# A change to a kernel

A Trainium2 kernel in raw Bass. Each change is traced through the code before it is run; then its result is given, and at the end why.

## The inputs

From the reference program:

~~~python
D_MODEL = 1024
BATCH = 1
SEQ = 512
DEPTH = 2
GRID_W = 64
CTX_LEN = 256
N_MIXERS = 2
N_CONV_LAYERS = (DEPTH + 1) // 2
N_ATTN_LAYERS = DEPTH // 2
CONV_WIDTH = 31
HEAD_DIM = 64
N_HEADS = D_MODEL // HEAD_DIM
N_KV_HEADS = N_HEADS // 4
GQA_GROUP = N_HEADS // N_KV_HEADS
QKV_DIM = (N_HEADS + 2 * N_KV_HEADS) * HEAD_DIM
WINDOW = 128
BLOCK = 128
ROPE_BASE = 10000.0
D_FF = 2816
FFN_CONV_WIDTH = 3
EPS = 1e-6
NEG = -1e30
DEPTH_2 = 1
MIX_WIDTH = D_MODEL
ATTN_HEADS = 6
ATTN_KV_HEADS = 2
ATTN_GROUP = ATTN_HEADS // ATTN_KV_HEADS
ATTN_WIDTH = ATTN_HEADS * HEAD_DIM
ATTN_KV_WIDTH = ATTN_KV_HEADS * HEAD_DIM
BLOCK_Q = 128
N_BUCKETS = 32
MAX_EXACT = N_BUCKETS // 2
MAX_DISTANCE = WINDOW
RWKV_HEADS = 6
RWKV_HEAD_DIM = 64
RWKV_WIDTH = RWKV_HEADS * RWKV_HEAD_DIM
D_DECAY_LORA = 32
D_AAA_LORA = 32
D_MV_LORA = 16
D_GATE_LORA = 64
RWKV_SHIFT_COLS = 3 * RWKV_WIDTH + D_DECAY_LORA + D_AAA_LORA + D_GATE_LORA
MEM_TOKENS = 256
MEM_HEADS = 4
CONV_WIDTH_2 = 3
def setup_inputs(seed=0):
    out = dict(first_inputs(seed))
    for name, value in second_inputs(seed + 1).items():
        if name != "x":
            out[name + "_2"] = value
    return out
def setup_inputs(seed=0):
    import zlib
    import numpy as np
    out = dict(_drawn_inputs(seed))
    spreads = {}
    factors = {'norm1_g': 3.09,
     'conv_b_pw1': 8.0,
     'conv_b_dw': 4.605,
     'conv_ln_g': 2.749,
     'conv_ln_b': 7.936,
     'conv_b_pw2': 4.519,
     'attn_sink': 64.0,
     'ffn_b_dw': 4.151,
     'attn_q_norm_2': 5.678,
     'attn_k_norm_2': 5.225,
     'attn_sinks_2': 41.488,
     'rwkv_w2_2': 8.394,
     'rwkv_k_k_2': 26.946,
     'rwkv_ln_b_2': 33.91,
     'mem_norm_g_2': 6.989,
     'mem_q_norm_2': 8.0,
     'mem_k_norm_2': 8.0,
     'conv_b_2': 11.91,
     'rel_bias_2': 4.381,
     'rwkv_a2_2': 3.026,
     'rwkv_k_a_2': 4.545,
     'rwkv_ln_w_2': 6.387,
     'ffn_norm_g_2': 2.743}
    for name, (base, spread) in spreads.items():
        noise = np.random.default_rng([zlib.crc32(name.encode()), seed]).standard_normal(out[name].shape)
        drawn = base * np.exp(spread * noise) if base else spread * noise
        out[name] = jnp.asarray(drawn.astype(out[name].dtype))
    for name, factor in factors.items():
        out[name] = (out[name] * factor).astype(out[name].dtype)
    return out
~~~

## The kernel

This version passes the check below. Parts that the changes do not touch are left out, as marked.

~~~python
from contextlib import ExitStack
import concourse.bass as bass
from concourse import mybir
import numpy as np
P = 128
D = 1024
KD = D // P
SEQ = 512
CTX = 256
TOK = SEQ + CTX
DFF = 2816
FT = DFF // P
HALF = FT // 2
HD = 64
# ... lines 15 to 20 left out
KAPPA = float(np.exp(-0.5))
NEG = -1e30
F32 = mybir.dt.float32
F32R = mybir.dt.float32r
U32 = mybir.dt.uint32
ALU = mybir.AluOpType
# ... lines 27 to 32 stand in the diff
    ("c", 8), ("c_ctx", 8), ("ada_b", 96), ("norm1_g", 16), ("norm2_g", 16), ("final_g", 8),
    ("conv_b_pw1", 16), ("conv_w_dw", 8 * TAPS), ("conv_b_dw", 8), ("conv_ln_g", 8), ("conv_ln_b", 8),
    ("conv_b_pw2", 8), ("ffn_w_dw", 2 * 3 * 2 * FT), ("ffn_b_dw", 2 * 2 * FT),
    ("mix_norm_g_2", 8), ("mem_norm_g_2", 8), ("ffn_norm_g_2", 8), ("conv_w_2", 3 * 2 * FT),
# ... lines 37 to 68 left out
def constants():
# ... lines 70 to 84 left out
    inv = np.float32(10000.0) ** (-np.arange(n_freq, dtype=np.float32) / np.float32(n_freq))
    pos = np.arange(SEQ)
    row, col = (pos // 64).astype(np.float32), (pos % 64).astype(np.float32)
    ang = np.concatenate([row[None] * inv[:, None], col[None] * inv[:, None]], 0).astype(np.float32)
    cos, sin = np.tile(np.cos(ang), (4, 1)), np.tile(np.sin(ang), (4, 1))
    q, k = np.arange(P)[:, None], np.arange(P)[None]
    before = np.where(k >= q, 0.0, NEG).astype(np.float32)
    after = np.where(k <= q, 0.0, NEG).astype(np.float32)
    first = np.concatenate([rot, low, high, cos, sin, before, after], 1)
    anti = eye[:, ::-1].copy()
# ... lines 95 to 105 stand in the diff
    inside = (dist >= 0) & (dist < 128)
    dd = np.clip(dist, 0, 127)
    large = 16 + (np.log(np.maximum(dd, 1).astype(np.float32) / np.float32(16)) / np.float32(np.log(128 / 16))
                  * np.float32(16)).astype(np.int32)
    bucket = np.where(dd < 16, dd, np.minimum(large, 31))
    hot = np.zeros((P, 384), np.float32)
# ... lines 112 to 115 left out
class Program:
    def __init__(self, nc, ctx, A):
# ... lines 118 to 198 left out
        def nxt(name, shape, dt=F32):
            nonlocal o
            t = at(name, o, shape, dt)
            o += int(np.prod(shape)) * 4
            return t
# ... lines 204 to 229 left out
        self.k2_hi = nxt("k2_hi", [2, SEQ], F32R)
        self.fr2 = nxt("fr2", [2 * P], F32R)
        assert o <= r_g + 2 * 640 * 4
        o = r_g + 2 * 640 * 4
        self.pj_r = at("pj_r", o, [17, SEQ], F32R)
# ... lines 235 to 241 stand in the diff
        self.w0b = nxt("w0b", [384])
        r_av = o
        self.av = nxt("av", [3, SEQ])
        assert o <= r_g + 2 * HALF * TOK * 4, o - r_g
        o = r_av
        self.hot = nxt("hot", [384])
        self.rr = nxt("rr", [384])
        self.relb = nxt("relb", [8])
        self.tz = at("tz", r_s + 13312, [6, 2 * P])
        o = r_s
        self.sig = nxt("sig", [4, 384])
        self.ex = nxt("ex", [3, SEQ])
        self.dd = nxt("dd", [2, SEQ])
        self.hq = nxt("hq", [2, SEQ])
        o = r_s
        self.m4 = nxt("m4", [2, 6, 512])
# ... lines 258 to 265 stand in the diff
        o = r_mkv
        self.x0 = nxt("x0", [384])
# ... lines 268 to 274 stand in the diff
        self.ps = ctx.enter_context(nc.psum_tensor("ps", [P, 4096], F32))
    def sem(self, name, counting=True):
        return self.ctx.enter_context(self.nc.semaphore(name))
    def pair(self, n, lo=0, hi=TOK):
        return self.ps[:, n * 1024 + lo:n * 1024 + hi]
# ... lines 280 to 297 left out
def build_in(nc, ctx, A, out, stop):
    M = Program(nc, ctx, A)
    sem = M.sem
    ident, ones, head1 = M.kb[:, 0:P], M.kb[:, P:2 * P], M.kb[:, 2 * P:3 * P]
# ... lines 302 to 445 left out
    def high(act, name, it, u):
# ... lines 447 to 457 left out
        act.activation(M.w_hi[:, slot, 0:K * P], M.raw[:, slot, 0:K * P], ACT.Copy).then_inc(hi_ready, 1)
# ... lines 459 to 469 left out
    def tile_products(pe, name, u, t0, tn, k):
        K, q0 = ROWS_OF[name], Q0[name]
        slot, pair = (q0 + u) % 2, PW1_PAIR[u] if name == "pw1" else (q0 + u) % 4
        hi, lo = moved(name)
# ... lines 474 to 488 left out
        for n, (t0, tn) in enumerate(segs):
# ... lines 490 to 496 left out
        for step in range(KD + LAG):
# ... lines 498 to 531 left out
    def start_sp(sp):
# ... lines 533 to 551 left out
        sp.dma_start(M.sinks[:, 0:16], A["attn_sink"][0:1, :].to_broadcast([P, 16])).then_inc(s_cst, 16)
        sp.dma_start(M.sinks[:, 16:22], A["attn_sinks_2"][0:1, :].to_broadcast([P, 6])).then_inc(s_cst, 16)
# ... lines 554 to 558 left out
    def ada_first_load(eng, tiles):
        for n in tiles:
            eng.dma_start(M.ada_first[n], ada_src[:, 0, :, n * 256:(n + 1) * 256]).then_inc(s_ada[n], 16)
# ... lines 562 to 617 left out
    def start_act(act):
        for k in range(KD):
            act.wait_ge(start_t, done(k + 1))
            act.activation(M.h[:, k, :], M.pair(k % 3), ACT.Copy).then_inc(start_c, 1)
        for n, bank in enumerate(PRM_BANKS):
# ... lines 623 to 660 left out
    def group_act(act, g, layer, column):
# ... lines 662 to 665 left out
        act.activation(rows_, M.ps[:, mods_at(g):mods_at(g) + 256], ACT.Copy).then_inc(mod_rows, 1)
# ... lines 667 to 750 left out
    def norm_source(eng, name, k):
        if name == "ln":
            eng.wait_ge(cv_cent, done(k + 1))
            return M.cv[:, k, 0:TOK]
        if name == "n10":
            eng.wait_ge(start_c, done(k + 1))
        else:
            eng.wait_ge(h_ready, done(H[NORM_H[name]] - 8 + k + 1))
# ... lines 759 to 767 left out
        for t0, tn in (BOTH if w == TOK else LAT):
# ... lines 769 to 784 left out
    def add_square_dve(dve, name, k):
# ... lines 786 to 791 left out
        dve.tensor_tensor(M.n_t[:, 0, 0:w], M.n_sq[:, k % 2, 0:w], M.n_t[:, 0, 0:w], ALU.add).then_inc(sq_used, 1)
    def early_act(act, stream, m):
        if stream in EARLY and m:
            square_act(act, EARLY[stream], m - 1)
        if stream == "down11":
            if m < KD:
                act.wait_ge(mem_t, done(m + 1))
                act.activation(M.h[:, m, SEQ:TOK], M.pair(m % 4, SEQ, SEQ + CTX), ACT.Copy).then_inc(mem_ready, 1)
# ... lines 800 to 825 left out
    def parts_act(act, X, k):
        t0, t1 = X.cols
# ... lines 828 to 836 left out
        act.activation(X.hi[:, k, :], M.h[:, k, t0:t1], ACT.Identity, scale=X.gain(k), bias=0.0).then_inc(X.high, 1)
        if k >= 2:
            act.wait_ge(X.sum, done(k - 1))
        for n, g in enumerate(X.squares):
            dst = M.n_sq if k else M.n_t
            ins = act.activation(dst[:, n, t0:t1], M.h[:, k, t0:t1], ACT.Square, scale=g(k) if g else 1.0)
        ins.then_inc(X.sq, 1)
    def parts_dve(dve, X, k):
        t0, t1 = X.cols
        dve.wait_ge(X.high, done(k + 1))
        dve.scalar_tensor_tensor(out=X.lo[:, k, :], in0=M.h[:, k, t0:t1], scalar=X.gain(k),
                                 in1=X.hi[:, k, :].bitcast(F32), op0=ALU.mult, op1=ALU.subtract).then_inc(X.x, 1)
# ... lines 849 to 853 left out
        for n in range(len(X.squares)):
            ins = dve.tensor_tensor(M.n_t[:, n, t0:t1], M.n_sq[:, n, t0:t1], M.n_t[:, n, t0:t1], ALU.add)
        ins.then_inc(X.sum, 1)
# ... lines 857 to 883 left out
    def mix_stats_dve(dve):
# ... lines 885 to 887 left out
        dve.tensor_tensor(M.rt0[:, :], odd(3), M.rt0[:, :], ALU.add).then_inc(mix_t, 1)
# ... lines 889 to 901 left out
    def norm_act(act, name):
# ... lines 903 to 915 left out
        for k in range(KD):
# ... lines 917 to 923 left out
            for s, t0, t1 in norm_segs(name):
                scale, shift = scale_of(name, k, s)
                ins = act.activation(dst[:, t0:t1], M.n_t[:, k % 2, t0:t1], fn, scale=scale, bias=shift)
            act.drain()
            act.activation(M.x_hi[:, k, 0:w], M.n_y[:, k % 2, 0:w], ACT.Copy).then_inc(y_ready, 1)
# ... lines 929 to 948 left out
    def prime(eng, sems):
        for s_ in sems:
            eng.drain().then_inc(s_, LEAD)
# ... lines 952 to 984 left out
    M.rows_out_t = rows_out
# ... lines 986 to 990 left out
    DVE_TAPS = TAPS - PE_TAPS
    NEXT_AT = 18
    def pw1_dve(dve):
        q0 = Q0["pw1"]
        cw = COL["conv_w_dw"]
        def gated(j):
            dve.wait_ge(tile_done, done(q0 + 2 * j + 2))
            dve.wait_ge(gate_ready, done(j + 1))
            for t0, t1, at in ((0, SEQ, VLAT), (SEQ, TOK, VCTX)):
                ins = dve.scalar_tensor_tensor(out=M.vp[:, j, at:at + t1 - t0], in0=M.pair(j % 2, t0, t1),
                                               scalar=M.col("conv_b_pw1", j), in1=M.gate[:, j % 2, t0:t1],
                                               op0=ALU.add, op1=ALU.mult)
            ins.then_inc(v_ready, 1)
        dve.wait_ge(zero_ready, done(3))
        gated(0)
        for j in range(8):
            dve.wait_ge(v_ready, done(j + 1))
            dve.wait_ge(pe_taps, done(j + 1))
            for i in range(DVE_TAPS):
# ... lines 1010 to 1012 left out
                for n, (t0, t1, at) in enumerate(((0, SEQ, VLAT), (SEQ, TOK, VCTX))):
# ... lines 1014 to 1016 left out
                    step = 2 * (DVE_TAPS * j + i) + n
                    if i:
                        dve.wait_ge(tap_done, done(step - 1))
# ... lines 1020 to 1051 left out
        for t0, t1, half in ((0, 384, 0), (384, SEQ, 1), (SEQ, TOK, 1)):
# ... lines 1053 to 1055 left out
        for t0, tn in BOTH:
# ... lines 1057 to 1059 left out
    def diag_pool(pool, j):
        if j >= 2:
            pool.wait_ge(pe_taps, done(j - 1))
        for tap in range(PE_TAPS):
            c = COL["conv_w_dw"] + tap * 8 + j
            ins = pool.tensor_scalar(M.diag[j % 2][tap], ident, M.prm[:, c:c + 1], None, ALU.mult)
        ins.then_inc(diag_ready, 1)
    def cv_sum_pool(pool, j):
# ... lines 1068 to 1072 left out
        if j == 1:
            pool.tensor_tensor(M.cv_sum, halves(0), halves(1), ALU.add).then_inc(cv_sum, 1)
            return
        pool.wait_ge(cv_sum, done(j - 1))
        pool.tensor_tensor(M.cv_sum, M.cv_sum, halves(j), ALU.add).then_inc(cv_sum, 1)
# ... lines 1078 to 1086 left out
    def mean_dve(dve):
        pair = Q0["pw2"] % 4
        dve.wait_ge(mu_ready, done(1))
        for k in range(KD):
            dve.scalar_tensor_tensor(out=M.cv[:, k, :], in0=M.pair(pair), scalar=-1.0 / D, in1=M.cv[:, k, :],
                                     op0=ALU.mult, op1=ALU.add).then_inc(cv_cent, 1)
    def pw2_act(act):
        q0 = Q0["pw2"]
        for m in range(8):
            high(act, "pw2", m // 4, m % 4)
            act.wait_ge(tile_done, done(q0 + m + 1))
            for s, (t0, tn) in enumerate(BOTH):
                o = M.pair((q0 + m) % 4, t0, t0 + tn)
                ins = act.activation(o, o, ACT.Identity, scale=M.mods[:, 16 + m, s:s + 1],
                                     bias=M.b2g1[:, s, m:m + 1])
            ins.then_inc(f_res, 1)
            early_act(act, "pw2", m)
        early_act(act, "pw2", 8)
    def pw2_dve(dve):
        q0 = Q0["pw2"]
        for m in range(8):
            dve.wait_ge(f_res, done(m + 1))
            dve.tensor_tensor(M.h[:, m, :], M.pair((q0 + m) % 4), M.h[:, m, :], ALU.add).then_inc(evac, 1)
# ... lines 1110 to 1120 left out
    def up_act(act, b, hf, w):
# ... lines 1122 to 1124 left out
        for it, u in chunks(act, 2 * HALF):
# ... lines 1126 to 1135 left out
            for t, pr, dst in ((0, pa, M.f_a), (1, pb, M.f_b)):
                ins = act.activation(dst[:, slot, 0:w], M.pair(pr, 0, w), ACT.Identity,
                                     scale=ffn_cols(b, zero_tap, t, hf, j), bias=ffn_cols(b, None, t, hf, j))
            ins.then_inc(mid_ready, 1)
# ... lines 1140 to 1143 left out
            act.activation(g_hi[:, bass.ds(j, 1), 0:w], M.pair(pb, 0, w), ACT.Copy).then_inc(ghi_ready, 1)
    def up_dve(dve, b, hf, w):
# ... lines 1146 to 1149 left out
        for it, u in chunks(dve, 2 * HALF):
            if b == 2:
                o = M.pair((q0 + u) % 4, 0, w)
                dve.wait_ge(tile_done, done(q0 + 4 * it + u + 1))
                ins = dve.tensor_tensor(o, o, M.rt[:, :], ALU.mult)
                if u % 2:
                    ins.then_inc(scaled, 1)
# ... lines 1157 to 1162 left out
            for n, tap in enumerate(t for t in range(3) if SHIFTS[b][t]):
# ... lines 1164 to 1166 left out
                for t, pr, dst in ((0, pa, M.f_a), (1, pb, M.f_b)):
                    for t0, t1 in segs:
                        o0, o1 = (t0 - sh, t1) if sh < 0 else (t0, t1 - sh)
                        ins = dve.scalar_tensor_tensor(
# ... lines 1171 to 1173 left out
            ins.then_inc(taps_ready, 1)
# ... lines 1175 to 1239 left out
    def att_pe(pe, X):
# ... lines 1241 to 1248 left out
        def turn(u):
            x = X.units[u]
            pe.wait_ge(att_n, done(X.u0 + u + 1))
            for m, (k0, nk, _) in enumerate(x.parts):
                j = X.piece[u] + m
                if j >= 3:
                    eng, count = X.pieces[j - 3]
# ... lines 1256 to 1285 left out
    def bring_out(eng, copy, X, u, which, turned, brought):
        x, g = X.units[u], X.group_of[u]
        for m, (k0, nk, by) in enumerate(x.parts):
# ... lines 1289 to 1291 left out
            eng.wait_ge(turned, done(X.t0 + j + 1))
            if g >= 2:
                eng.wait_ge(att_o, done(X.g0 + g - 1))
# ... lines 1295 to 1297 left out
    def att_dve(dve, X):
# ... lines 1299 to 1312 left out
        def low(g):
            grp = X.groups[g]
            dve.wait_ge(att_h, done(X.g0 + g + 1))
            dve.tensor_tensor(grp.lo, grp.acc, grp.hi.bitcast(F32), ALU.subtract).then_inc(att_x, 1)
# ... lines 1317 to 1325 left out
    def att_act(act, X):
        n_u = len(X.units)
        def exps(u):
            x, b = X.units[u], u % 4
            act.wait_ge(att_m, done(X.u0 + u + 1))
            if u >= 3:
                act.wait_ge(att_t, done(X.t0 + X.turned[u - 3]))
# ... lines 1333 to 1337 left out
        def high_part(g):
            grp = X.groups[g]
            act.wait_ge(att_o, done(X.g0 + g + 1))
            act.activation(grp.hi, grp.acc, ACT.Copy).then_inc(att_h, 1)
# ... lines 1342 to 1353 left out
    def qkv_act(act):
        q0 = Q0["qkv"]
        def split(n):
            act.wait_ge(q_sum, done(n + 1))
            act.activation(M.q2[0:HD, n, 0, :], rope_ps(n)[0:HD, :], ACT.Copy)
            act.activation(M.q2[HD:P, n, 1, :], rope_ps(n)[HD:P, :], ACT.Copy).then_inc(q_hi, 1)
        for n in range(12):
# ... lines 1361 to 1363 left out
            if n < 8:
                if n >= 4:
                    act.wait_ge(q_sum, done(n - 3))
                act.activation(M.qs[:, n % 4, :], M.pair(pr, 0, SEQ), ACT.Copy).then_inc(evac, 1)
            else:
                dst = (M.k_ if n < 10 else M.v_)[:, n % 2, :]
                act.activation(dst, M.pair(pr), ACT.Copy).then_inc(evac, 1)
# ... lines 1371 to 1403 left out
    def qkv_dve(dve):
# ... lines 1405 to 1410 left out
        for n, x in enumerate(rope_tiles()):
# ... lines 1412 to 1416 left out
            if n < 8:
                dve.tensor_tensor(rope_ps(n), rope_ps(n), M.gate[:, n % 2, 0:SEQ], ALU.add).then_inc(q_sum, 1)
            else:
                dve.tensor_tensor(x, rope_ps(n), M.gate[:, n % 2, 0:SEQ], ALU.add).then_inc(rope_c, 1)
# ... lines 1421 to 1450 left out
    def prep_act(act):
        for g in range(4):
            act.wait_ge(turn_t, done(g + 1 + g // 2))
            act.activation(M.k_hi[:, g, :], M.pair(DUP_PAIR[g]), ACT.Copy).then_inc(turn_c, 1)
# ... lines 1455 to 1463 left out
    def groups1():
        eye_r, ones_r = M.fr[:, 0:P], M.fr[:, P:2 * P]
        before, after = M.fr[:, 2 * P:3 * P], M.fr[:, 3 * P:4 * P]
        out_ = []
        for g in range(4):
            for i in range(4):
                lo, hi = max(i - 1, 0), min(i + 1, 3)
                nb = (hi - lo + 1) * P
                nk = CTX + nb
                heads = []
# ... lines 1474 to 1510 left out
    def wo_dve(dve):
        q0 = Q0["wo"]
        for m in range(8):
            dve.wait_ge(tile_done, done(q0 + m + 1))
            o = M.h[:, m, 0:SEQ]
            dve.scalar_tensor_tensor(out=o, in0=M.pair((q0 + m) % 4, 0, SEQ), scalar=M.mods[:, 48 + 16 + m, 0:1],
                                     in1=o, op0=ALU.mult, op1=ALU.add).then_inc(evac, 1)
# ... lines 1518 to 1520 left out
    class Steps:
        def __init__(self, name, names):
            self.sem, self.names, self.next = sem(name), names, 0
        def after(self, eng, name):
            eng.wait_ge(self.sem, done(self.names.index(name) + 1))
        def mark(self, ins, name):
            assert self.names[self.next] == name, (self.names[self.next], name)
            self.next += 1
            ins.then_inc(self.sem, 1)
# ... lines 1530 to 1583 stand in the diff
        act.wait_ge(g_ready, done(4 * HALF))
        act.dma_start(M.ks[:, :], A["k_second"]).then_inc(s_k2, 16)
        act.dma_start(M.lw[0:32, :], A["rwkv_w2_2"][0]).then_inc(s_k2, 16)
        act.dma_start(M.lw[32:64, :], A["rwkv_a2_2"][0]).then_inc(s_k2, 16)
        act.dma_start(M.lw[64:128, :], A["rwkv_g2_2"][0]).then_inc(s_k2, 16)
        act.dma_start(M.w0b[:, :], A["rwkv_w0_2"][0:1, :].to_broadcast([P, 384])).then_inc(s_k2, 16)
# ... lines 1590 to 1643 left out
        V_S.mark(dve.scalar_tensor_tensor(out=x if i in (3, 6, 7) else odd(r, w), in0=x, scalar=M.col(gain),
                                          in1=odd(r, w), op0=ALU.mult, op1=ALU.mult), f"head{i}")
# ... lines 1646 to 1711 left out
    BIAS_BANK = (0, 1, 3)
    def w_in_act(act):
# ... lines 1714 to 1717 left out
        for p in range(17):
# ... lines 1719 to 1736 left out
            if p == 9:
                T_S.after(act, "mkd")
                for b in (0, 1):
                    ins = act.activation(M.x_hi[:, 2 * b:2 * b + 2, SEQ:TOK], halves(odd(b)), ACT.Copy)
# ... lines 1741 to 1746 left out
            if p == 12:
# ... lines 1748 to 1751 left out
                for g in (0, 1):
                    ins = act.activation(M.k2_hi[:, g, :], odd(g), ACT.Copy)
# ... lines 1754 to 1759 left out
            if p == 15:
                T_S.after(act, "bias")
                for n in range(3):
                    ins = act.activation(M.bias[:, 2 * n:2 * n + 2, :], halves(odd(BIAS_BANK[n])), ACT.Copy,
                                         scale=1.0 / SCALE)
                S_S.mark(ins, "bhi")
    def w_in_dve(dve):
# ... lines 1767 to 1781 left out
        for p in range(17):
# ... lines 1783 to 1801 left out
            if p == 10:
                S_S.after(dve, "mkhi")
                for b in (0, 1):
                    ins = dve.tensor_tensor(M.x_lo[:, 2 * b:2 * b + 2, SEQ:TOK], halves(odd(b)),
# ... lines 1806 to 1810 left out
            if p == 13:
                S_S.after(dve, "khi")
                for g in (0, 1):
                    ins = dve.tensor_tensor(M.k2_lo[g][:, :], odd(g), M.k2_hi[:, g, :].bitcast(F32), ALU.subtract)
                V_S.mark(ins, "klo")
            if p == 16:
                S_S.after(dve, "bhi")
                for n in range(3):
                    ins = dve.scalar_tensor_tensor(out=M.bias_lo[:, 2 * n:2 * n + 2, :], in0=halves(odd(BIAS_BANK[n])),
# ... lines 1820 to 1823 left out
    def groups2():
        out_ = []
        for i in range(4):
            lo = max(i - 1, 0)
            nb = (i - lo + 1) * P
            heads = []
# ... lines 1830 to 1855 left out
        for hh in range(4):
            rows_ = slice(HD * (hh % 2), HD * (hh % 2) + HD)
            heads = []
# ... lines 1859 to 1873 left out
    r_t = [M.pj[:, 5 + c, :] for c in C3]
    k_t = [M.pj[:, 8 + c, :] for c in C3]
# ... lines 1876 to 1878 left out
    kk_t = [M.pj[:, 3, :], M.pj[:, 4, :], M.pj[:, 15, :]]
    a_t = [M.av[:, c, :] for c in C3]
# ... lines 1881 to 1925 left out
    def rw_pre_act(act):
# ... lines 1927 to 1950 left out
        def exps(c):
# ... lines 1952 to 1954 left out
            for n in N4:
# ... lines 1956 to 1959 left out
                ins = act.activation(M.ex[:, 2, t], sums(c)[:, n, 0, :], ACT.Exp, scale=KAPPA, bias=minus)
# ... lines 1961 to 2009 left out
    def by_parity(hh):
        at = (6 + hh % 2) * 512 + (hh // 2) * HD
        return M.ps[:, at:at + HD]
    def bank(b, n=384, at=0):
        return M.ps[:, b * 512 + at:b * 512 + at + n]
    def heads(ap, h=3):
        return ap.rearrange("p (h x) -> p h x", h=h)
    def of_parity(ap, p):
        return ap.rearrange("p (c a x) -> p a c x", c=3, a=2)[:, p, :, :]
    STATE_AT = 256
# ... lines 2020 to 2065 stand in the diff
            if q_ == 0:
                if n:
                    V_S.after(pe, f"yn{n - 1}")
            else:
                S_S.after(pe, f"tok{q_ - 2}{n}" if q_ == 2 else f"yt{n - 1}") if q_ == 2 or n else None
# ... lines 2071 to 2097 stand in the diff
            for c in C3:
                for hh in (2 * c, 2 * c + 1):
                    pe.matmul(place(hh), M.tok[:, 0, hh * HD:(hh + 1) * HD], M.u[:, hh * HD:(hh + 1) * HD],
                              start=True, stop=False, skip_group_check=True)
                for hh in (2 * c, 2 * c + 1):
                    mm = pe.matmul(place(hh), M.tok[:, 1, hh * HD:(hh + 1) * HD], M.tok[:, 2, hh * HD:(hh + 1) * HD],
# ... lines 2104 to 2110 stand in the diff
                    pe.matmul(by_parity(hh), M.m4[:, n % 2, hh, 3 * P:4 * P], M.tok[:, 2, hh * HD:(hh + 1) * HD],
                              start=True, stop=False)
                for hh in (2 * c, 2 * c + 1):
                    mm = pe.matmul(by_parity(hh), M.m4[:, n % 2, hh, P:2 * P], M.u[:, hh * HD:(hh + 1) * HD],
# ... lines 2115 to 2119 left out
        def turned(n):
            V_S.after(pe, f"yn{n}")
            for c in C3:
                mm = pe.transpose(bank(6, P, c * P), M.y[:, c * P:(c + 1) * P], ident)
            T_S.mark(mm, f"yt{n}")
        V_S.after(pe, "ezs")
        for n in N4:
# ... lines 2127 to 2166 stand in the diff
        def turned(n):
            T_S.after(act, f"yt{n}")
            for c in C3:
                ins = act.activation(M.y1[:, c, :], bank(6, P, c * P), ACT.Identity,
                                     scale=M.col("rwkv_ln_w_2", c), bias=M.col("rwkv_ln_b_2", c))
            S_S.mark(ins, f"yt{n}")
        def high_part(n):
            V_S.after(act, f"y3{n}")
            S_S.mark(act.activation(M.x_hi[:, 3:6, n * P:(n + 1) * P], M.y1[:, :, :], ACT.Copy), f"hi{n}")
        def tokens(n, q_):
            T_S.after(act, f"tok{q_}{n}")
# ... lines 2178 to 2202 stand in the diff
            V_S.mark(dve.copy_predicated(M.m4[:, n % 2, hs, :],
                                         k_mask4.bitcast(U32).unsqueeze(1).to_broadcast([P, 3, 512]),
                                         heads(M.ps[:, 1536 * gr:1536 * (gr + 1)])), f"mask{gr}{n}")
            V_S.after(dve, f"mask{gr}{n}")
            V_S.mark(level(dve, n, 0, gr), f"lv0{gr}{n}")
        def inv_start(n, gr):
            hs = slice(3 * gr, 3 * gr + 3)
# ... lines 2210 to 2224 stand in the diff
            return M.gn[:, i, :].unsqueeze(2).to_broadcast([P, 6, HD])
        def state_and_variance(n):
            T_S.after(dve, f"y{n}")
            if n < 3:
                ps_s = M.ps[:, 7 * 512 + STATE_AT:7 * 512 + STATE_AT + 192].rearrange("p (c x) -> p c x", c=3)
                if n:
                    dve.tensor_tensor(M.z[:, :, :], ps_s, M.z[:, :, :], ALU.add)
                    dve.drain()
                for c in C3:
                    src = M.z[:, c, :] if n else ps_s[:, c, :]
                    ins = dve.tensor_scalar(M.z[:, c, :], src, M.cend[:, 3, c, n:n + 1], None, ALU.mult)
# ... lines 2236 to 2249 left out
        def normed(n):
# ... lines 2251 to 2254 left out
        def gated(n):
            S_S.after(dve, f"yt{n}")
            for c in C3:
                b = M.h[:, 2 * c + n // 2, SEQ + (n % 2) * P:SEQ + (n % 2 + 1) * P]
                dve.tensor_tensor(M.y1[:, c, :], M.y1[:, c, :], b, ALU.add)
            dve.drain()
            V_S.mark(dve.tensor_tensor(M.y1[:, :, :], M.y1[:, :, :], M.pj[:, 0:3, n * P:(n + 1) * P], ALU.mult), f"y3{n}")
        def low_part(n):
# ... lines 2263 to 2280 stand in the diff
        q0 = Q0["w_out"]
        def final(m):
            o = M.h[:, m, 0:SEQ]
            dve.scalar_tensor_tensor(out=o, in0=o, scalar=M.col("final_g", m), in1=M.r1[:, :], op0=ALU.mult, op1=ALU.mult)
        final(0)
        for m in range(8):
# ... lines 2287 to 2291 left out
            dve.tensor_tensor(o, M.pair((q0 + m) % 4, 0, SEQ), o, ALU.add).then_inc(evac, 1)
# ... lines 2293 to 2295 left out
    M.n_param_dma = count_param_dmas()
# ... lines 2297 to 2309 left out
    def _(pool):
        prime(pool, [P_S.sem, lo_ready, zero_ready, diag_ready, cv_sum])
# ... lines 2312 to 2319 left out
        pool.wait_ge(start_c, done(3 + KD))
        pool.memset(M.vp[:, :, :], 0.0).then_inc(zero_ready, 1)
        for name in used_streams:
            if name == "w_out":
                low_stream(pool, name, 0, 2)
                V_S.after(pool, "abc2")
                pool.memset(M.m4[:, :, :, :], 0.0).then_inc(zero_ready, 1)
                rw_pool(pool)
                low_stream(pool, name, 2, 8)
                continue
            if name == "pw1":
                pw1_pool(pool)
# ... lines 2332 to 2342 left out
        for st in order:
# ... lines 2344 to 2380 left out
        for st in order:
# ... lines 2382 to 2428 left out
        for st in order:
# ... lines 2430 to 2483 left out
~~~

## The check

Each version is built for the chip and then run in the instruction-level simulator with its race detector on. The run must end, and the outputs must be finite and agree with the reference within bounds. A version can fail by a data race, a semaphore race, a deadlock, NaN or inf, wrong values, a read of memory that it has not written, or a refusal by the build. The simulator fills memory that was never written with NaN and refuses most reads of bytes that still belong to an earlier tile.

## Change 1, to the kernel above

~~~diff
--- before.py
+++ after.py
@@ -27,6 +27,7 @@
 ACT = mybir.ActivationFunctionType
 AX = mybir.AxisListType
 LEAD = 8
+LEVELS = 6
 def done(n):
     return n + LEAD
 PARAM_ROWS = [
@@ -95,11 +96,13 @@
     s, t = q, k
     strict, upto = (s < t).astype(np.float32), (s <= t).astype(np.float32)
     tri = np.concatenate([upto, strict], 1)
-    mask = np.concatenate([strict, upto, strict, upto], 1)
-    levels = []
-    for e in range(7):
+    sb, tb = s % HD, np.arange(HD)[None]
+    blocks = np.concatenate([(sb < tb).astype(np.float32), np.repeat((s < HD).astype(np.float32), HD, 1)], 1)
+    mask = np.concatenate([blocks, upto, strict, upto], 1)
+    levels = [(sb == tb).astype(np.float32)]
+    for e in range(LEVELS):
         b = 1 << e
-        levels.append(((s // (2 * b) == t // (2 * b)) & (s // b % 2 == 0) & (t // b % 2 == 1)).astype(np.float32))
+        levels.append(((sb // (2 * b) == tb // (2 * b)) & (sb // b % 2 == 0) & (tb // b % 2 == 1)).astype(np.float32))
     second = np.concatenate([low, high, anti, tri, mask] + levels, 1)
     j = np.arange(384)
     dist = 255 - j
@@ -235,7 +238,7 @@
         self.pj = nxt("pj", [17, SEQ])
         r_mkv = o
         self.mkv = nxt("mkv", [4, CTX])
-        self.ks = nxt("ks", [3 * P + 2 * P + 4 * P + 7 * P])
+        self.ks = nxt("ks", [3 * P + 2 * P + 4 * P + 7 * P])[:, 0:9 * P + (LEVELS + 1) * HD]
         r_b = o
         self.bias = nxt("bias", [6, 2 * P], F32R)
         self.lw = nxt("lw", [384])
@@ -258,8 +261,8 @@
         assert o <= r_s + 8 * ln
         behind = [at(f"behind{i}", r_x + i * KD * TOK * 4, [KD, TOK]) for i in (0, 1)]
         self.kg = behind[1][:, 6:8, SEQ:TOK]
-        self.lv, self.mt = (behind[0][:, 0:6, SEQ + i * P:SEQ + (i + 1) * P] for i in (0, 1))
-        self.inv_t = [behind[1][:, 0:6, SEQ + i * P:SEQ + (i + 1) * P] for i in (0, 1)]
+        self.lv, self.mt = (behind[0][:, 0:6, SEQ + i * HD:SEQ + (i + 1) * HD] for i in (0, 1))
+        self.inv_t = [behind[1][:, 0:6, SEQ + i * HD:SEQ + (i + 1) * HD] for i in (0, 1)]
         o = r_b
         self.tok = nxt("tok", [3, 384])
         self.y = nxt("y", [384])
@@ -268,7 +271,7 @@
         self.u = nxt("u", [384])
         self.z = nxt("z", [3, HD])
         o = r_g
-        self.inv = nxt("inv", [6, P])
+        self.inv = nxt("inv", [6, HD])
         self.y1 = nxt("y1", [3, P])
         self.ysq = at("ysq", self.mod_rows_at, [384])
         self.at = at
@@ -1530,54 +1533,55 @@
     N4, C3 = range(4), range(3)
     def tensor_steps(n):
         last = {e: [f"{s}{n - 1}" for s in x] if n else [] for e, x in
-                {-1: ["x0"], 0: ["u"], 1: ["s", "y"], 3: ["yt"]}.items()}
-        own = {3: [f"tok0{n}"], 5: [f"tok1{n}", f"tok2{n}"]}
+                {-1: ["x0a"], 0: ["ua"], 1: ["x0b"], 2: ["ub"], 3: ["s", "y"], 5: ["yt"]}.items()}
         out_ = [f"mat0{n}", f"mat1{n}"] + last[-1] + [f"m00{n}", f"m01{n}"] + last[0]
-        for e in range(1, 7):
-            out_ += [f"mt{e}0{n}", f"mt{e}1{n}"] + last.get(e, []) + own.get(e, [])
+        for e in range(1, LEVELS):
+            out_ += [f"mt{e}0{n}", f"mt{e}1{n}"] + last.get(e, []) + ([f"tok0{n}"] if e == 5 else [])
             out_ += [f"inv{e}0{n}", f"inv{e}1{n}"]
-        return out_
+        return out_ + [f"tok1{n}", f"tok2{n}"]
     def scalar_steps(n):
-        last = {e: [f"{x}{n - 1}"] if n else [] for e, x in {-1: "x0", 0: "u", 2: "sd", 3: "yt", 4: "hi"}.items()}
-        own = {3: [f"tok0{n}"], 5: [f"tok1{n}", f"tok2{n}"]}
+        last = {e: [f"{x}{n - 1}"] if n else [] for e, x in
+                {-1: "x0a", 0: "ua", 1: "x0b", 2: "ub", 4: "sd", 5: "yt", 6: "hi"}.items()}
         out_ = last[-1] + last[0]
-        for e in range(1, 7):
-            out_ += [f"mt{e}0{n}", f"mt{e}1{n}"] + last.get(e, []) + own.get(e, [])
-        return out_
+        for e in range(1, LEVELS):
+            out_ += [f"mt{e}0{n}", f"mt{e}1{n}"] + last.get(e, [])
+        return out_ + [f"tok0{n}", f"tok1{n}", f"tok2{n}"] + last[6]
     def vector_steps(n):
         last = {e: [f"{s}{n - 1}" for s in x] if n else [] for e, x in
-                {1: ["st", "var"], 2: ["yn"], 3: ["y3"], 4: ["lo"]}.items()}
+                {3: ["st", "var"], 4: ["yn"], 5: ["y3"]}.items()}
         out_ = [f"mask0{n}", f"lv00{n}", f"mask1{n}", f"lv01{n}"]
-        for e in range(7):
+        for e in range(LEVELS):
             out_ += [f"inv{e}0{n}", f"inv{e}1{n}"] + last.get(e, [])
+            out_ += [f"lo{n - 2}"] if e == 0 and n >= 2 else []
         return out_
     T_S = Steps("step_t", [f"head{i}" for i in (6, 7, 0, 1, 2, 3, 4, 5)] + ["mkd", "rr", "kd", "vt", "mv", "bias"]
                 + [f"z{n}" for n in N4] + [f"a{c}" for c in C3] + ["kk0", "bonus0"] + [f"g{c}" for c in C3]
                 + ["cum0", "cum1", "cum2", "kk1", "bonus1", "kk2", "bonus2"]
-                + [x for n in N4 for x in tensor_steps(n)] + ["x03", "u3", "y3", "yt3"])
+                + [x for n in N4 for x in tensor_steps(n)] + ["x0a3", "ua3", "x0b3", "ub3", "y3", "yt3"])
     S_S = Steps("step_s", ["fr", "sq6", "rms6", "sq7", "rms7", "sq0", "rms0", "sq1", "rms1", "sq2", "qhi0", "rms2", "sq3",
                            "qhi1", "rms3", "sq4", "qhi2", "os7", "rms4", "sq5", "os8", "rms5", "qhi4", "os9", "qhi5",
                            "mkhi", "os10", "os11", "rr", "os12", "khi", "vt", "os13", "mv", "os14", "os15", "bhi",
                            "os16", "low"]
                 + [f"sig{n}" for n in N4] + [f"a{c}" for c in C3] + ["kk0"] + [f"g{c}" for c in C3]
                 + ["cend0", "exp0", "cend1", "kk1", "exp1", "cend2", "kk2", "exp2", "ez"]
-                + [x for n in N4 for x in scalar_steps(n)] + ["x03", "u3", "sd3", "yt3", "hi3"])
+                + [x for n in N4 for x in scalar_steps(n)] + ["x0a3", "ua3", "x0b3", "ub3", "sd3", "yt3", "hi3"])
     V_S = Steps("step_v", ["fr", "head6", "head7", "head0", "head1", "qlo0", "head2", "qlo1", "head3", "qlo2", "y7", "head4",
                            "y8", "head5", "qlo4", "y9", "qlo5", "y10", "mklo", "y11", "y12", "y13", "klo", "y14",
                            "y15", "y16", "blo"] + [f"z{n}" for n in N4]
                 + ["kk0", "rk0", "kn0", "bonus0", "cend0", "abc0"]
                 + [x for c in (1, 2) for x in (f"cend{c}", f"kk{c}", f"rk{c}", f"kn{c}", f"bonus{c}", f"abc{c}")]
                 + ["ezs"]
-                + [x for n in N4 for x in vector_steps(n)] + ["var3", "yn3", "y33", "lo3"])
-    P_S = Steps("step_p", [f"lv{e}{gr}{n}" for n in N4 for e in range(1, 7) for gr in (0, 1)])
+                + [x for n in N4 for x in vector_steps(n)] + ["lo2", "var3", "yn3", "y33", "lo3"])
+    P_S = Steps("step_p", [f"lv{e}{gr}{n}" for n in N4 for e in range(1, LEVELS) for gr in (0, 1)])
     s_k2 = sem("s_k2", False)
     s_rr = sem("s_rr", False)
     s_tz = sem("s_tz", False)
     k_low, k_high, k_anti = (M.ks[:, i * P:(i + 1) * P] for i in range(3))
     k_tri = M.ks[:, 3 * P:5 * P]
     k_mask4 = M.ks[:, 5 * P:9 * P]
+    k_eye = M.ks[:, 9 * P:9 * P + HD]
     def k_level(e):
-        return M.ks[:, (9 + e) * P:(10 + e) * P]
+        return M.ks[:, 9 * P + (1 + e) * HD:9 * P + (2 + e) * HD]
     rr_dram = nc.dram_tensor("rr_scratch", (6, 384), F32, kind="Internal").ap()
     def tables_act(act):
         act.wait_ge(tile_done, done(Q0["mem_kv"]))
@@ -2020,46 +2024,56 @@
     GROUPS = ((0, range(0, 3)), (1, range(3, 6)))
     def level(eng, n, e, gr):
         hs = slice(3 * gr, 3 * gr + 3)
-        return eng.tensor_tensor(M.lv[:, hs, :], M.m4[:, n % 2, hs, 0:P],
-                                 k_level(e).unsqueeze(1).to_broadcast([P, 3, P]), ALU.mult)
+        return eng.tensor_tensor(M.lv[:, hs, :], M.m4[:, n % 2, hs, 0:HD],
+                                 k_level(e).unsqueeze(1).to_broadcast([P, 3, HD]), ALU.mult)
     def rw_pool(pool):
         for n in N4:
-            for e in range(1, 7):
+            for e in range(1, LEVELS):
                 for gr in (0, 1):
                     if e == 1:
                         V_S.after(pool, f"inv0{gr}{n}")
                     else:
                         T_S.after(pool, f"mt{e - 1}{gr}{n}")
                     P_S.mark(level(pool, n, e, gr), f"lv{e}{gr}{n}")
+    HALVES = (slice(0, HD), slice(HD, P))
     def rw_pe(pe):
         def mats(n, gr, hs):
             if n:
-                V_S.after(pe, f"inv6{gr}{n - 1}")
+                V_S.after(pe, f"inv5{gr}{n - 1}")
             t = slice(n * P, (n + 1) * P)
+            t0, t1 = slice(n * P, n * P + HD), slice(n * P + HD, (n + 1) * P)
             for hh in hs:
                 r, c = head_rows(hh), hh // 2
-                for q_, (lhs, rhs) in enumerate(((a_t, kk_t), (a_t, r_t), (k_t, kk_t), (k_t, r_t))):
+                pe.matmul(bank(hh, P)[HALVES[0], :], a_t[c][r, t0], kk_t[c][r, t], start=True, stop=True)
+                pe.matmul(bank(hh, HD)[HALVES[1], :], a_t[c][r, t1], kk_t[c][r, t1], start=True, stop=True)
+                for q_, (lhs, rhs) in ((1, (a_t, r_t)), (2, (k_t, kk_t)), (3, (k_t, r_t))):
                     mm = pe.matmul(bank(hh, P, q_ * P), lhs[c][r, t], rhs[c][r, t], start=True, stop=True)
             T_S.mark(mm, f"mat{gr}{n}")
         def first_level(n, gr, hs):
             V_S.after(pe, f"lv0{gr}{n}")
             for i, hh in enumerate(hs):
-                mm = pe.transpose(bank(3 * gr, P, i * P), M.lv[:, hh, :], ident)
+                for b in HALVES:
+                    mm = pe.matmul(bank(3 * gr, HD, i * HD)[b, :], M.lv[b, hh, :], ident[b, b], start=True, stop=True)
             T_S.mark(mm, f"m0{gr}{n}")
         def level_times_inv(n, e, gr, hs):
             P_S.after(pe, f"lv{e}{gr}{n}")
             V_S.after(pe, f"inv{e - 1}{gr}{n}")
             for i, hh in enumerate(hs):
-                mm = pe.matmul(bank(3 * gr, P, i * P), M.lv[:, hh, :], M.inv[:, hh, :], start=True, stop=True)
+                for b in HALVES:
+                    mm = pe.matmul(bank(3 * gr, HD, i * HD)[b, :], M.lv[b, hh, :], M.inv[b, hh, :], start=True, stop=True)
             T_S.mark(mm, f"mt{e}{gr}{n}")
         def inv_step(n, e, gr, hs):
             S_S.after(pe, f"mt{e}{gr}{n}")
             inv_t = M.inv_t[n % 2]
-            if e < 6:
+            if e < LEVELS - 1:
                 for i, hh in enumerate(hs):
-                    pe.matmul(bank(3 * gr + 1, P, i * P), inv_t[:, hh, :], M.mt[:, hh, :], start=True, stop=True)
+                    for b in HALVES:
+                        pe.matmul(bank(3 * gr + 1, HD, i * HD)[b, :], inv_t[b, hh, :], M.mt[b, hh, :], start=True,
+                                  stop=True)
             for i, hh in enumerate(hs):
-                mm = pe.matmul(bank(3 * gr + 2, P, i * P), M.mt[:, hh, :], inv_t[:, hh, :], start=True, stop=True)
+                for b in HALVES:
+                    mm = pe.matmul(bank(3 * gr + 2, HD, i * HD)[b, :], M.mt[b, hh, :], inv_t[b, hh, :], start=True,
+                                   stop=True)
             T_S.mark(mm, f"inv{e}{gr}{n}")
         def tokens(n, q_):
             t = slice(n * P, (n + 1) * P)
@@ -2071,27 +2085,36 @@
             for c in C3:
                 mm = pe.transpose(bank((7, 6, 7)[q_], P, c * P), (a_t, k_t, v_t)[q_][c][:, t], ident)
             T_S.mark(mm, f"tok{q_}{n}")
-        def x0(n):
-            S_S.after(pe, f"tok2{n}")
-            if n:
-                V_S.after(pe, f"st{n - 1}")
-            t = slice(n * P, (n + 1) * P)
+        def x0(n, half):
+            b = HALVES[half]
+            if half == 0:
+                S_S.after(pe, f"tok2{n}")
+                if n:
+                    V_S.after(pe, f"st{n - 1}")
+            else:
+                S_S.after(pe, f"ua{n}")
+            t = slice(n * P + half * HD, n * P + half * HD + HD)
             for c in C3:
-                for hh in (2 * c, 2 * c + 1):
-                    mm = pe.matmul(by_parity(hh), M.m4[:, n % 2, hh, 2 * P:3 * P], M.tok[:, 2, hh * HD:(hh + 1) * HD],
-                                   start=True, stop=(n == 0))
-                for hh in (2 * c, 2 * c + 1) if n else ():
+                pair_ = (2 * c, 2 * c + 1)
+                for hh in pair_:
+                    mm = pe.matmul(by_parity(hh)[b, :], M.m4[:, n % 2, hh, 2 * P + half * HD:2 * P + half * HD + HD],
+                                   M.tok[:, 2, hh * HD:(hh + 1) * HD], start=True, stop=(n == 0 and half == 0))
+                for hh in pair_ if n else ():
                     r = head_rows(hh)
-                    mm = pe.matmul(by_parity(hh), kk_t[c][r, t], M.z[r, c, :], start=False, stop=True)
-            T_S.mark(mm, f"x0{n}")
-        def u(n):
-            S_S.after(pe, f"x0{n}")
+                    mm = pe.matmul(by_parity(hh)[b, :], kk_t[c][r, t], M.z[r, c, :], start=False, stop=(half == 0))
+                for hh in pair_ if half else ():
+                    mm = pe.matmul(by_parity(hh)[b, :], M.m4[:, n % 2, hh, HD:P],
+                                   M.u[:, hh * HD:(hh + 1) * HD], start=False, stop=True)
+            T_S.mark(mm, f"x0{'ab'[half]}{n}")
+        def u(n, half):
+            b = HALVES[half]
+            S_S.after(pe, f"x0{'ab'[half]}{n}")
             for hh in H6:
-                mm = pe.matmul(bank(6, HD, hh * HD), M.inv_t[n % 2][:, hh, :], M.x0[:, hh * HD:(hh + 1) * HD],
+                mm = pe.matmul(bank(6, HD, hh * HD)[b, :], M.inv_t[n % 2][b, hh, :], M.x0[b, hh * HD:(hh + 1) * HD],
                                start=True, stop=True)
-            T_S.mark(mm, f"u{n}")
+            T_S.mark(mm, f"u{'ab'[half]}{n}")
         def state(n):
-            S_S.after(pe, f"u{n}")
+            S_S.after(pe, f"ub{n}")
             def place(hh):
                 at = 7 * 512 + STATE_AT + hh // 2 * HD
                 return M.ps[head_rows(hh), at:at + HD]
@@ -2104,7 +2127,7 @@
                                    start=False, stop=True, skip_group_check=True)
             T_S.mark(mm, f"s{n}")
         def y(n):
-            S_S.after(pe, f"u{n}")
+            S_S.after(pe, f"ub{n}")
             t = slice(n * P, (n + 1) * P)
             for c in C3:
                 for hh in (2 * c, 2 * c + 1):
@@ -2127,40 +2150,46 @@
             for gr, hs in GROUPS:
                 mats(n, gr, hs)
             if n:
-                x0(n - 1)
+                x0(n - 1, 0)
             for gr, hs in GROUPS:
                 first_level(n, gr, hs)
             if n:
-                u(n - 1)
-            for e in range(1, 7):
+                u(n - 1, 0)
+            for e in range(1, LEVELS):
                 for gr, hs in GROUPS:
                     level_times_inv(n, e, gr, hs)
                 if n and e == 1:
+                    x0(n - 1, 1)
+                if n and e == 2:
+                    u(n - 1, 1)
+                if n and e == 3:
                     state(n - 1)
                     y(n - 1)
-                if e == 3:
+                if e == 5:
                     if n:
                         turned(n - 1)
                     tokens(n, 0)
-                if e == 5:
-                    tokens(n, 1)
-                    tokens(n, 2)
                 for gr, hs in GROUPS:
                     inv_step(n, e, gr, hs)
-        V_S.after(pe, "inv613")
-        x0(3)
-        u(3)
+            tokens(n, 1)
+            tokens(n, 2)
+        V_S.after(pe, "inv513")
+        for half in (0, 1):
+            x0(3, half)
+            u(3, half)
         y(3)
         turned(3)
     def rw_act(act):
-        def x0(n):
-            T_S.after(act, f"x0{n}")
+        def x0(n, half):
+            b = HALVES[half]
+            T_S.after(act, f"x0{'ab'[half]}{n}")
             for p in (0, 1):
-                ins = act.activation(of_parity(M.x0[:, :], p), heads(bank(6 + p, 192)), ACT.Copy)
-            S_S.mark(ins, f"x0{n}")
-        def u(n):
-            T_S.after(act, f"u{n}")
-            S_S.mark(act.activation(M.u[:, :], bank(6), ACT.Copy), f"u{n}")
+                ins = act.activation(of_parity(M.x0[b, :], p), heads(bank(6 + p, 192)[b, :]), ACT.Copy)
+            S_S.mark(ins, f"x0{'ab'[half]}{n}")
+        def u(n, half):
+            b = HALVES[half]
+            T_S.after(act, f"u{'ab'[half]}{n}")
+            S_S.mark(act.activation(M.u[b, :], bank(6)[b, :], ACT.Copy), f"u{'ab'[half]}{n}")
         def deviation(n):
             V_S.after(act, f"var{n}")
             S_S.mark(act.activation(M.gn[:, 2, :], M.gn[:, 1, :], ACT.Sqrt, scale=1.0 / HD, bias=gn_eps_col), f"sd{n}")
@@ -2178,25 +2207,32 @@
             S_S.mark(act.activation(M.tok[:, q_, :], bank((7, 6, 7)[q_]), ACT.Copy), f"tok{q_}{n}")
         for n in N4:
             if n:
-                x0(n - 1)
-                u(n - 1)
-            for e in range(1, 7):
+                x0(n - 1, 0)
+                u(n - 1, 0)
+            for e in range(1, LEVELS):
                 for gr in (0, 1):
                     T_S.after(act, f"mt{e}{gr}{n}")
-                    S_S.mark(act.activation(M.mt[:, 3 * gr:3 * gr + 3, :], heads(bank(3 * gr)), ACT.Copy),
+                    S_S.mark(act.activation(M.mt[:, 3 * gr:3 * gr + 3, :], heads(bank(3 * gr, 3 * HD)), ACT.Copy),
                              f"mt{e}{gr}{n}")
+                if n and e == 1:
+                    x0(n - 1, 1)
                 if n and e == 2:
+                    u(n - 1, 1)
+                if n and e == 4:
                     deviation(n - 1)
-                if n and e == 3:
+                if n and e == 5:
                     turned(n - 1)
-                if n and e == 4:
-                    high_part(n - 1)
-                for q_ in {3: (0,), 5: (1, 2)}.get(e, ()):
-                    tokens(n, q_)
-        for step in (x0, u, deviation, turned, high_part):
+            for q_ in (0, 1, 2):
+                tokens(n, q_)
+            if n:
+                high_part(n - 1)
+        for half in (0, 1):
+            x0(3, half)
+            u(3, half)
+        for step in (deviation, turned, high_part):
             step(3)
     def rw_dve(dve):
-        eye3 = ident.unsqueeze(1).to_broadcast([P, 3, P])
+        eye3 = k_eye.unsqueeze(1).to_broadcast([P, 3, HD])
         def masked(n, gr):
             hs = slice(3 * gr, 3 * gr + 3)
             T_S.after(dve, f"mat{gr}{n}")
@@ -2210,15 +2246,15 @@
             V_S.after(dve, f"lv0{gr}{n}")
             dve.tensor_tensor(M.inv_t[n % 2][:, hs, :], M.lv[:, hs, :], eye3, ALU.add)
             T_S.after(dve, f"m0{gr}{n}")
-            dve.tensor_tensor(M.inv[:, hs, :], heads(bank(3 * gr)), eye3, ALU.add)
+            dve.tensor_tensor(M.inv[:, hs, :], heads(bank(3 * gr, 3 * HD)), eye3, ALU.add)
             V_S.mark(dve.drain(), f"inv0{gr}{n}")
         def inv_sums(n, e, gr):
             hs = slice(3 * gr, 3 * gr + 3)
             inv, inv_t = M.inv[:, hs, :], M.inv_t[n % 2][:, hs, :]
             T_S.after(dve, f"inv{e}{gr}{n}")
-            if e < 6:
-                dve.tensor_tensor(inv, heads(bank(3 * gr + 1)), inv, ALU.add)
-            dve.tensor_tensor(inv_t, heads(bank(3 * gr + 2)), inv_t, ALU.add)
+            if e < LEVELS - 1:
+                dve.tensor_tensor(inv, heads(bank(3 * gr + 1, 3 * HD)), inv, ALU.add)
+            dve.tensor_tensor(inv_t, heads(bank(3 * gr + 2, 3 * HD)), inv_t, ALU.add)
             V_S.mark(dve.drain(), f"inv{e}{gr}{n}")
         y6, q6 = heads(M.y[:, :], 6), heads(M.ysq[:, :], 6)
         def over_head(i):
@@ -2263,18 +2299,21 @@
             S_S.after(dve, f"hi{n}")
             V_S.mark(dve.tensor_tensor(M.x_lo[:, 3:6, n * P:(n + 1) * P], M.y1[:, :, :],
                                        M.x_hi[:, 3:6, n * P:(n + 1) * P].bitcast(F32), ALU.subtract), f"lo{n}")
-        of_last = {1: state_and_variance, 2: normed, 3: gated, 4: low_part}
+        of_last = {3: state_and_variance, 4: normed, 5: gated}
         dve.wait_ge(zero_ready, done(4))
         for n in N4:
             for gr in (0, 1):
                 masked(n, gr)
             for gr in (0, 1):
                 inv_start(n, gr)
-            for e in range(1, 7):
+            if n >= 2:
+                low_part(n - 2)
+            for e in range(1, LEVELS):
                 for gr in (0, 1):
                     inv_sums(n, e, gr)
                 if n and e in of_last:
                     of_last[e](n - 1)
+        low_part(2)
         for step in (state_and_variance, normed, gated, low_part):
             step(3)
     def w_out_dve(dve):
~~~

### Trace

1. Diff in order.
   - `LEVELS = 6`.
   - `constants`: the first mask quarter becomes two 64-column blocks; a 64-wide eye and six 64-wide levels replace seven 128-wide ones.
   - `M.ks` is sliced to 9·128+7·64 = 1600 columns.
   - `lv`, `mt`, `inv_t` and `inv` become 64 wide, and `y1` moves down 1536 bytes.
   - Step lists: `x0`/`u` split into a/b; `tok*`, `s`, `y`, `sd`, `hi`, `lo` move.
   - PE: block matmuls on partition halves of banks 0-5; `x0`/`u` by halves on banks 6 and 7.
   - ACT, DVE and Pool: narrower operands and a moved order.

2. Constants. Columns: low, high, anti take 384, tri 256, mask 64+64+384 = 512, so mask is 640..1151 = `5*P:9*P`. The eye is at 1152, and level e at 1152+(1+e)·64, matching `k_eye` and `k_level`. Six levels with b = 1..32 build a 64-block inverse. The total of 1600 equals the slice and fits the 16·128 allocation. Agreed.

3. Step marks, since `mark` asserts order.
   - PE, n≥1: mat0, mat1, x0a, m00, m01, ua, mt1, x0b, inv1, mt2, ub, inv2, mt3, s, y, inv3, mt4, inv4, mt5, yt, tok0, inv5, tok1, tok2. `tensor_steps` gives the same.
   - ACT: x0a, ua, mt1, x0b, mt2, ub, mt3, mt4, sd, mt5, yt, tok0..2, hi, same as the list.
   - DVE: inv0, then `lo{n-2}` for n = 2 and 3, st/var at 3, yn at 4, y3 at 5; tail lo2, var3, yn3, y33, lo3. Same.
   - Pool: e 1..5. Same.

4. Can the moved waits close a cycle? Middle trip n=1: PE `x0(0,0)` waits for `tok20`, which ACT marks after trip 0. `x0(0,1)` waits for ACT `ua0`, queued ahead of ACT's mt1. `inv_step(1)` needs ACT mt1, which precedes x0b. `state(0)` needs ub0, which ACT issues at e=2. DVE's `state_and_variance(0)` needs y0, issued by PE ahead of inv3. `deviation` needs var0 from DVE's e=3. `turned(0)` on PE needs yn0 from DVE's e=4, which needs sd0, which needs var0 and, ahead of it on ACT, mt4. tok1 waits for `yt0`, which ACT reaches after mt5; tok2 waits for ACT's tok0. `high_part(0)` needs y30, after inv5, which PE issues before tok1. `low_part(0)` at n=2 finds hi0 already due. Tail: lo2 needs hi2, at the end of ACT's trip 3. No cycle appears.

5. Bank sharing. `first_level` writes bank 3·gr after `lv0`, which follows the mask read of that group. `mats` waits for `inv5{gr}{n-1}`, whose DVE drain follows the reads of banks 3gr+1 and 3gr+2; bank 3gr's last ACT read is mt5, which inv5 required. On banks 6 and 7, ua waits for S x0a, x0b for S ua, ub for S x0b, and y and s for S ub. tok0 (bank 7) and yt (bank 6) wait for yn, tok1 (bank 6) for S yt, and tok2 (bank 7) for S tok0. Each PE write has a wait behind the preceding reader.

6. Accumulation in `x0`. At n=0, half 0 has one matmul with start and stop true. At n=0, half 1: start with stop=False, then the u term with stop=True. At n≥1, half 1: three matmuls, only the last stopping. Heads 2c and 2c+1 sit in different banks, and each head's group ends before the next c starts. The Trainium skill's PSUM page says a starting matmul clears written-bits over the bank by the quadrants written, so half 1 (partitions 64-127) leaves half 0 alone. In half 0 a later head's start clears bits of finished groups, whose data stays.

7. Arithmetic. Rows 0-63 of the first quarter hold a(t0)·kk(all 128), and rows 64-127, columns 0-63, hold a(t1)·kk(t1). After masking, columns 0-63 hold both diagonal blocks and columns 64-127 hold the cross block in rows 0-63. `x0` half 1 adds `m4[:, .., HD:P]` transposed times u, the plus sign agreeing with `lv + eye`. `u` half uses `inv_t[b]` on `x0[b]`. This is block substitution. Replacing the transpose by a matmul against `ident[b, b]` gives the same transposed block. lhsT and rhs start on the same partition (0 or 64), and the output starts at 0 or 64: legal tiles.

8. Does the mask read something unwritten? `copy_predicated` reads 512 columns of each bank, and rows 64-127, columns 64-127, are not written by the new mats. The mask is 0 there, so the stale value is not taken. `M.ps` is one tensor used throughout by earlier streams (`M.pair(k % 3)`, the projections), so it holds old matmul results. m4 keeps its memset zeros: `pool.memset(M.m4[:, :, :, :], 0.0)`, waited for by `zero_ready, done(4)`.

9. Does `x0(0,1)` read unwritten u? It reads `M.u[:, ...]` on all 128 partitions, but only `M.u[0:64]` has been written at n=0. Rows 64-127 are multiplied by zero rows of m4, so only NaN, inf or a refused read would matter. u is at r_mkv+1536..3072, within the 4096 bytes of `M.mkv` [4, 256]. That buffer holds the memory keys and values; its writes are left out, but it is consumed before this point (`mkd`, `mv`). These are one kernel's fixed-address overlays, so the bytes should be finite projections. No printed line writes those u rows first, so this remains the weakest place. For n≥1, rows 64-127 hold the preceding u, finite, and the next write follows T x0b.

10. Reuse in SBUF. `tok(n)` is rewritten after ACT has waited for T yt{n-1}, issued behind y(n-1), state and x0b, the last readers. z is rewritten after T y{n-1}, later than x0b's read. `inv_t` and m4 alternate by n; u(n-1,1) at e=2 reads the other slot, and the next write to that slot follows mat{n+1}. lv at level 0 follows T mat{n}, behind mt5; Pool lv1 follows inv0, which followed both m0 and DVE's read. The moved y1 lands in bytes that inv formerly occupied in the same phase. y1(n-1) is read by `low_part` at n+1, before yn{n}, which PE `turned(n)` awaits before ACT overwrites y1.

11. Forecast: orders, marks, banks and arithmetic agree. The riskiest access is `M.u[:, ...]` in `x0(0,1)`, covered by zero m4 rows and the overlaid `M.mkv` bytes. A pass is expected; the residual risk is a refused read or a NaN there.

Verdict before the run: it passes the check (chance of passing: 69 in 100).

### Result

The version read memory that it had not written, or went out of bounds.

~~~text
RuntimeError: Attempt to read data for sbuf tensor u_143 (id: 100) accessed memory that's potentially conflicting with
  - mkv_123 (line 129, 
~~~

## Trying a fix

Step 9 found it: `u_143` is `M.u`, and the bytes still belong to `mkv_123` (the message is cut there). A repair must give `M.u[64:128]` an owner before `x0(0, 1)`; one zero write keeps the 128-row matmul and avoids different row tiles meeting in bank 7.

~~~diff
--- before.py
+++ after.py
@@ -2302,4 +2302,5 @@
         of_last = {3: state_and_variance, 4: normed, 5: gated}
         dve.wait_ge(zero_ready, done(4))
+        dve.memset(M.u[HD:P, :], 0.0)
         for n in N4:
             for gr in (0, 1):
~~~

The write precedes the drain marked `inv000`, and PE passes `inv510` before `x0(0, 1)`, so the read finds zeros under zero `m4` rows. ACT overwrites them only after T `ub0`. No step count or space changes. The new risk is a late access to `M.mkv` in left-out lines; Vector is likely behind all of them through its waits on the later T and S steps. A second hidden fault further on is the larger doubt. Chance of passing: 82 in 100.

The patched version passed the check.

The run confirms that zeroing `M.u[64:128]` once ends the refused read; the patched version was not run on a chip. It cures the fault and gives up no part of the change, at the price of one Vector write. "A repair must give `M.u[64:128]` an owner" is too strong: under this check the operands of the `u` term could instead stop at partition 63, with added ordering (not run). From n = 1 on, odd heads would then write bank 7 from two row tiles, which would need its own ordering. That Vector follows the accesses to `M.mkv` is a guess at left-out lines.

## Why change 1 failed

The rule is in the check's text: most reads of bytes that still belong to an earlier tile are refused, and this one was, whatever their value. Before the change these rows were protected because `act.activation(M.u[:, :], bank(6), ACT.Copy)` wrote all 128 partitions before any read.

On a chip the stale rows meet `m4` rows that the memset and the mask keep zero, so finite leftovers give zero. Harm would need NaN or inf in `mkv`, whose writes are not printed; likely only the checker objects (not run).

The trace in hindsight. Step 9 went wrong. It found the exact access and then let the case rest on "the bytes should be finite", which assumes that only the value matters. The zero rows of `m4` do not bear on ownership.

Step 9 even mentioned a refused read, and step 11 downgraded it to residual risk, although this read occurs at n = 0 on every schedule.

The evidence was printed: `o = r_mkv`, `self.x0 = nxt("x0", [384])`, `self.u = nxt("u", [384])`, the half-wide write and the full-height matmul operand.

To carry over. When a change splits a buffer's write into partition halves, check that every first-trip read spans only rows already written under that name, by the split write or by an earlier one such as a memset; zero multipliers do not excuse reading the rest of an overlay under this check.
